# A change to a kernel

A Trainium2 kernel in Tile. Each change is traced through the code before it is run; then its result is given, and at the end why.

## The inputs

From the reference program:

~~~python
D_MODEL = 1024
BATCH = 1
SEQ = 512
DEPTH = 2
Q_BLOCK = 128
LN_EPS = 1e-5
RMS_EPS = 1e-5
N_BUCKETS = 32
MAX_DISTANCE = 2048
N_BIAS_COLS = 16
A_HEADS = 4
A_QK = 64
A_V = 128
B_PAIRS = ((128, 1), (512, 4), (2048, 16))
B_HEADS = 4
B_DIM = 64
C_HEADS = 8
C_KV_GROUPS = 2
C_DIM = 64
CMP_LEN = 32
CMP_STRIDE = 16
CMP_HIDDEN = 256
SLC_BLOCK = 64
SLC_TOP_N = 16
SLC_Q_CHUNK = 32
WIN_SIZE = 512
D_HEADS = 8
D_Q_LORA = 384
D_KV_LORA = 256
D_NOPE = 64
D_ROPE = 32
D_V = 64
ROPE_THETA = 10000.0
D_FF = 2816
CONV_W = 3
EVEN_SPLITS = (2 * A_HEADS * A_QK, 2 * A_HEADS * A_QK, A_HEADS * A_V, len(B_PAIRS) * 3 * B_HEADS * B_DIM)
EVEN_IN = sum(EVEN_SPLITS)
EVEN_OUT = A_HEADS * A_V + B_HEADS * B_DIM
ODD_SPLITS = (C_HEADS * C_DIM, 3 * 2 * C_KV_GROUPS * C_DIM, 3 * C_HEADS, D_Q_LORA, D_KV_LORA, D_ROPE)
ODD_IN = sum(ODD_SPLITS)
ODD_OUT = C_HEADS * C_DIM + D_HEADS * D_V
N_MIXERS = 2
N_LRU = (DEPTH + 1) // 2
N_RET = DEPTH // 2
D_RNN = 3 * D_MODEL // 2
CONV_W_2 = 4
def setup_inputs(seed=0):
    out = dict(first_inputs(seed))
    for name, value in second_inputs(seed + 1).items():
        if name != "x":
            out[name + "_2"] = value
    return out
def setup_inputs(seed=0):
    import zlib
    import numpy as np
    out = dict(_drawn_inputs(seed))
    spreads = {}
    factors = {'ev_lambda': 6.4,
     'ev_subln': 3.508,
     'od_q_norm': 8.0,
     'od_kv_norm': 8.0,
     'ffn_conv_b': 5.13,
     'lru_b_a_2': 8.0,
     'lru_b_x_2': 7.3,
     'od_cmp_pe': 5.679}
    for name, (base, spread) in spreads.items():
        noise = np.random.default_rng([zlib.crc32(name.encode()), seed]).standard_normal(out[name].shape)
        drawn = base * np.exp(spread * noise) if base else spread * noise
        out[name] = jnp.asarray(drawn.astype(out[name].dtype))
    for name, factor in factors.items():
        out[name] = (out[name] * factor).astype(out[name].dtype)
    return out
~~~

## The kernel

This version passes the check below. Parts that the changes do not touch are left out, as marked.

~~~python
import math
from collections import deque
from contextlib import ExitStack
import numpy as np
import concourse.bass as bass
import concourse.tile as tile
from concourse import mybir
from concourse.masks import make_identity
F32 = mybir.dt.float32
F32R = mybir.dt.float32r
AF = mybir.ActivationFunctionType
ALU = mybir.AluOpType
AX = mybir.AxisListType
ADD, SUB, MUL, MAX, MIN = ALU.add, ALU.subtract, ALU.mult, ALU.max, ALU.min
# ... lines 15 to 17 left out
BIG = 3.0e38
# ... lines 19 to 29 left out
def run(gen):
    for _ in gen:
# ... lines 32 to 62 left out
def start(gen, n):
    for _ in range(n):
        yield next(gen)
def pipeline(steps, stages, ready=None):
    depth = max(k for _, k in stages)
# ... lines 68 to 81 left out
class Core:
# ... lines 83 to 85 left out
    def __init__(self, ctx, tc, io):
        self.tc, self.nc, self.io = tc, tc.nc, io
        nc = tc.nc
        self.V, self.A, self.G, self.T = nc.vector, nc.scalar, nc.gpsimd, nc.tensor
# ... lines 90 to 116 left out
    def fr(self, *tiles):
        for t in tiles:
            kind, k, _ = self.where.pop(id(t))
            self.free[kind].append(k)
# ... lines 121 to 124 left out
    def ps(self, kind="mm"):
        q = self.kinds[kind]
        b = q[0]
        q.rotate(-1)
        return self.pp.tile([128, 512], F32, tag=f"bank{b}", name=self.name("p"))
    def unit(self, srcs, zero=0):
        self.units.append({"srcs": srcs, "left": 0, "tile": None, "zero": zero})
        return len(self.units) - 1
    def piece(self, u, view, a, b, direct=False):
        self.units[u]["left"] += 1
        self.plist.append((u, view, a, b, direct))
    def pump(self, split=True):
        while True:
# ... lines 138 to 151 left out
            if split and n < len(self.plist) and self.room():
                u, view, a, b, direct = self.plist[n]
                raw = self.units[u]["tile"]
                if raw is not None:
                    src = view(raw)
                    if direct:
                        self.live.append((u, src, None))
                    else:
                        self.live.append((None,) + self.split_piece(src, a, b))
# ... lines 161 to 169 left out
    def split_piece(self, src, a, b):
# ... lines 171 to 175 left out
        else:
# ... lines 177 to 179 left out
            for c in (0, m):
                s = self.al(F32R), self.al(F32R)
                slots.append(s)
                hi, lo = (t[:, :m * b].rearrange("p (a b) -> p a b", a=m) for t in s)
                parts.append((hi, lo, src[:, c:c + m]))
# ... lines 185 to 203 left out
    def get(self, n=1):
        for _ in range(self.held):
# ... lines 206 to 217 left out
    def mm3(self, out, lhs, rhs, start, stop):
        (lh, ll), (rh, rl) = lhs, rhs
        mm = self.T.matmul
        mm(out, lh, rh, start=start, stop=False)
        mm(out, lh, rl, start=False, stop=False)
        mm(out, ll, rh, start=False, stop=stop)
    step = 8
    def fm(self, ps, piece, kc=8, t0=0, t1=S):
        wh, wl = piece
        for k in range(kc):
            self.mm3(ps[:, t0:t1], (wh[:, k], wl[:, k]), (self.xh[:, k, t0:t1], self.xl[:, k, t0:t1]),
# ... lines 229 to 231 left out
    def fms(self, evacs, split=0):
        n = 0
        if split:
            self.flush(1)
            self.extra, self.eager = 0, False
            ws = self.get(split)
            pss = [self.ps() for _ in ws]
            for t0 in (0, 256):
                for k, (w, p) in enumerate(zip(ws, pss)):
# ... lines 241 to 254 left out
    def tm(self, lhs, kpers, n, done, tail=3, pack=False, kind="mm", before=None, extra=2, middle=None):
        if pack:
            two = [self.ps(kind), self.ps(kind)]
            pss = [two[i // 2][:, (i % 2) * 256:(i % 2) * 256 + n] for i in range(4)]
        else:
            two = [self.ps(kind) for _ in range(4)]
            pss = [p[:, :n] for p in two]
        K = sum(kpers)
        k0 = 0
        for j in range(len(kpers) - tail):
            (wh, wl), = self.get()
            for k in range(kpers[j]):
                if before:
                    before(k0 + k)
                for i in range(4):
                    self.mm3(pss[i], lhs(k0 + k, i), (wh[:, k], wl[:, k]), k0 + k == 0 and not (pack and i % 2),
# ... lines 271 to 273 left out
        if tail:
            self.extra = extra
            ws = self.get(tail)
            for i in range(4):
                k = k0
                for j, (wh, wl) in enumerate(ws):
                    if middle and i == 3 and j == MID[tail]:
                        middle()
                    for q in range(kpers[len(kpers) - tail + j]):
                        self.mm3(pss[i], lhs(k, i), (wh[:, q], wl[:, q]), k == 0, k == K - 1)
                        k += 1
                done(i, pss[i])
                yield (k - k0) * 3 * 216 * n // 512
        else:
            for i in range(4):
                if not pack:
                    done(i, pss[i])
        if pack:
            for h in range(2):
                done(h, two[h])
    def two_scores(self, outs, q, tiles, k, widths):
        for j, (a, b) in enumerate(((0, 0), (0, 1), (1, 0))):
            for e in range(2):
                r = slice(64 * e, 64 * e + 64)
                i, n = tiles[e], widths[e]
                self.T.matmul(outs[e][:, :n], q[a][r, i * 128:i * 128 + 128], k[b][r, :n], start=j == 0, stop=j == 2)
    def split(self, hi, lo, src, scale=None):
        if scale is None:
            self.A.copy(hi, src)
            self.V.tensor_tensor(lo, src, hi, op=SUB)
        else:
            self.A.activation(hi, src, AF.Copy if isinstance(scale, float) else AF.Identity, scale=scale)
            self.V.scalar_tensor_tensor(lo, src, scale, hi, op0=MUL, op1=SUB)
# ... lines 307 to 312 left out
    def to_xt(self, i, halves):
        for b in range(2):
            p = self.ps()
            for c in range(4):
                self.T.transpose(p[:, c * 128:(c + 1) * 128], halves[b][:, c * 128:(c + 1) * 128], self.ident)
            pv = p.rearrange("p (c t) -> p c t", c=4)
            t = slice(i * 128, (i + 1) * 128)
            self.split(self.xh[:, 4 * b:4 * b + 4, t], self.xl[:, 4 * b:4 * b + 4, t], pv)
    def rstd(self, out, var, scale, eps):
        self.A.activation(out, var, AF.Sqrt, bias=self.eps[eps], scale=scale)
        self.V.reciprocal(out, out)
    def residual(self, i, half, ps, alpha=ALPHA):
# ... lines 325 to 329 left out
    def layer_norm(self, i, gb, st):
# ... lines 331 to 337 left out
        self.A.activation(rs, mv[:, 1:2], AF.Sqrt, bias=self.eps[1e-5], scale=1.0)
# ... lines 339 to 341 left out
        self.A.activation(b, b, AF.Identity, scale=rs, bias=nb)
# ... lines 343 to 352 left out
    def rms_pre(self, i, g):
# ... lines 354 to 356 left out
        xs = self.xhalves(i)
        for b in range(2):
            self.A.activation(h[b], xs[b], AF.Square, accum_out=ss[:, b:b + 1])
        yield
        self.V.tensor_tensor(rs, ss[:, 0:1], ss[:, 1:2], op=ADD)
        self.A.activation(rs, rs, AF.Sqrt, bias=self.eps[1e-6], scale=1.0 / D)
        yield
        self.V.reciprocal(rs, rs)
        self.A.activation(h[1], xs[1], AF.Copy, scale=rs)
        self.G.tensor_tensor(h[1], h[1], g[:, 512:], op=MUL)
        self.V.scalar_tensor_tensor(h[0], xs[0], rs, g[:, :512], op0=MUL, op1=MUL)
# ... lines 368 to 370 left out
        self.pending.append((i, later))
# ... lines 372 to 375 left out
    def tail(self, i, norm, late):
        if i == 0:
            self.norms = []
        self.norms.append(norm)
# ... lines 380 to 391 left out
    def setup(self):
# ... lines 393 to 409 left out
        self.onehot = [self.al() for _ in range(3)]
# ... lines 411 to 414 left out
    def biases(self):
        nc = self.nc
        flat = self.dp.tile([16, 1536], F32, name="flat")
        for c, oh in enumerate(self.onehot):
            p = self.ps()
            self.T.matmul(p[:16], self.tbl, oh[:33], start=True, stop=True)
# ... lines 421 to 435 left out
    def param_rows(self):
# ... lines 437 to 447 left out
        for l in range(2):
# ... lines 449 to 451 left out
            ends.append(n)
# ... lines 453 to 456 left out
        ends.append(n)
# ... lines 458 to 462 left out
        ends.append(n)
        self.row_ends = ends
    def params(self):
# ... lines 466 to 468 left out
        for s, e in enumerate(ends):
            self.T.transpose(p[:, s * 128:s * 128 + e], rv[:e, s], self.ident[:e, :e])
        for s, e in enumerate(ends):
            self.V.tensor_copy(self.par[:, s, :e], p[:, s * 128:s * 128 + e])
        self.fr(rows)
    def mixer0_weights(self):
# ... lines 475 to 483 left out
        def qk(hp):
            us = []
            for base in (0, 512):
                us.append(self.unit([(lambda r, m=m: r.rearrange("p (k m n) -> p k m n", k=8, m=2)[:, :, m],
# ... lines 488 to 522 left out
    def mixer0(self):
        io, A, V, G, T = self.io, self.A, self.V, self.G, self.T
# ... lines 525 to 537 left out
        va = [self.ps("v") for _ in range(4)]
# ... lines 539 to 541 left out
        def values(*pairs):
            for j, i in pairs:
                wh, wl = self.live[j][1:]
                c = slice(i * 128, i * 128 + 128)
                for q in range(2):
                    k = 2 * j + q
                    self.mm3(va[i], (self.xh[:, k, c], self.xl[:, k, c]), (wh[:, q], wl[:, q]), k == 0, k == 7)
# ... lines 549 to 580 left out
        for j in range(2):
            V.tensor_tensor_reduce(out=lp[:, 256:320], in0=lp[:, 128 * j:128 * j + 64], in1=lp[:, 128 * j + 64:128 * j + 128],
                                   scale=1.0, scalar=0.0, op0=MUL, op1=ADD, accum_out=le[:, j:j + 1])
# ... lines 584 to 610 left out
        def dB(st):
# ... lines 612 to 615 left out
            for m in range(2):
                x = al()
                V.tensor_tensor_reduce(out=x[:, :nk], in0=st["s"][m][:, :nk], in1=strips[h][:, 384 - 128 * i:384 - 128 * i + nk],
                                       scale=-1.0, scalar=BIG, op0=ADD, op1=MIN, accum_out=nm[:, m:m + 1])
                A.activation(x[:, :nk], x[:, :nk], AF.Exp, scale=-1.0, bias=nm[:, m:m + 1], accum_out=st["den"][:, m:m + 1])
                st["p"].append(x)
# ... lines 622 to 631 left out
        def dT(st):
            p = st["t"] = self.ps("t")
            for k in range(st["i"] + 1):
                T.transpose(p[:, k * 128:k * 128 + 128], st["p"][0][:, k * 128:k * 128 + 128], self.ident)
# ... lines 636 to 640 left out
        def dD(st):
# ... lines 642 to 645 left out
            for k in range(i + 1):
                T.matmul(o[:, i * 128:i * 128 + 128], st["pt"][:, k * 128:k * 128 + 128], va[k][:, h * 128:h * 128 + 128],
# ... lines 648 to 662 left out
        def diff_end():
# ... lines 664 to 670 left out
            for h in range(4):
                p = self.ps("t")
                for j in range(4):
                    T.transpose(p[:, j * 128:j * 128 + 128], oa[h][:, j * 128:j * 128 + 128], self.ident)
# ... lines 675 to 677 left out
                A.activation(hi, p, AF.Copy, scale=g08)
# ... lines 679 to 685 left out
        def hv(p):
            rows = {}
            def done(h, ps):
                rows[h] = al()
                A.copy(rows[h], ps)
            yield from self.tm(v_lhs, [4, 4], 256, done, tail=0, pack=True)
# ... lines 692 to 703 left out
        def hq_evac(p, hc, ps):
            d = PD[p]
            z = Z[p, hc] = al()
            A.activation(z.rearrange("p (r j) -> p r j", r=d), perm(ps, d), AF.Copy, scale=0.125)
# ... lines 708 to 723 left out
        def scores(hc):
            pair_strips(hc)
            a, b = pst[hc]
            for p in range(3):
# ... lines 728 to 730 left out
                x = [(al(), al()) if p == 0 else al() for _ in range(2)]
                rows = slice(0, 64), slice(64, 128)
                if p == 0:
                    for i in range(4):
                        ps = [self.ps("s") for _ in range(2)]
                        k0, n = max(i - 1, 0) * 128, 256 if i else 128
                        for hd, r in enumerate(rows):
                            T.matmul(ps[hd][:, :n], z[r, i * 128:i * 128 + 128], kb[r, k0:k0 + n], start=True, stop=True)
                        for hd in range(2):
                            t, c = ((1, 256), (0, 0), (0, 256), (1, 0))[i]
                            V.tensor_tensor_reduce(out=x[hd][t][:, c:c + n], in0=ps[hd][:, :n],
                                                   in1=a[:, hd * 256 + 256 - n:hd * 256 + 256],
                                                   scale=1.0, scalar=-BIG, op0=ADD, op1=MAX,
                                                   accum_out=mst[:, 0, i, 2 * hc + hd:2 * hc + hd + 1])
                        yield 800
                else:
                    ps = [self.ps("s") for _ in range(2)]
                    for i in range(4):
                        c = slice(i * 128, i * 128 + 128)
                        for hd, r in enumerate(rows):
                            T.matmul(ps[hd][:, c], z[r, c], kb[r, c], start=True, stop=True)
# ... lines 752 to 766 left out
        def blocks(h):
            x0, x1 = SS[0, h]
            out = []
            for i in range(4):
                t, c = ((x1, 256), (x0, 0), (x0, 256), (x1, 0))[i]
                if i:
                    out.append((0, t, c, i - 1, i))
                    c += 128
                out.append((0, t, c, i, i))
            for p in (1, 2):
                for i in range(4):
                    out.append((p, SS[p, h], i * 128, i, i))
# ... lines 779 to 786 left out
        def exps(hc):
            hs = (2 * hc, 2 * hc + 1)
            for h in hs:
                for p, i, t, c, n in parts(h):
                    j = 4 * min(p, 1) + i
                    A.activation(t[:, c:c + n], t[:, c:c + n], AF.Exp, bias=nmx[hc][:, j, h % 2:h % 2 + 1],
# ... lines 793 to 801 left out
        def probs(hc):
# ... lines 803 to 811 left out
            for g in range(0, n + 2 * AHEAD, 2):
                if g < n:
                    ps = self.ps("t")
                    m = min(2, n - g)
                    for q in range(2 * m):
                        _, t, c, _, _ = bl[q // m][g + q % m]
                        T.transpose(ps[:, q * 128:q * 128 + 128], t[:, c:c + 128], self.ident)
                    pt = al()
                    (A.copy if g % 4 else V.tensor_copy)(pt[:, :m * 256], ps[:, :m * 256])
                    ahead.append((pt, m))
                if g >= 2 * AHEAD:
                    pt, m = ahead.popleft()
                    for q in range(m):
                        b = g - 2 * AHEAD + q
                        p, _, _, vi, i = bl[0][b]
                        for e in range(2):
                            c = (vi % 2) * 256 + hs[e] * 64
                            T.matmul(ocol(slice(64 * e, 64 * e + 64), p, i), vb[p, vi // 2][:, c:c + 64],
# ... lines 830 to 870 left out
    def out_proj(self, lhs, kpers, gb, alpha=ALPHA, after=None, side=None, before=None, tail=3, extra=2):
        st = [self.sm([128, 2, 6], tag="st") for _ in range(4)]
# ... lines 873 to 878 left out
        def norm(i, p):
# ... lines 880 to 884 left out
            else:
                self.pending.append((i, lambda: self.to_xt(i, self.xhalves(i))))
        run(self.tm(lhs, kpers, 512, lambda i, p: self.tail(i, norm(i, p), True), tail=tail, extra=extra,
                    middle=lambda: self.middle(0 if after else 1)))
    def shared(self, hc, stat, out, op):
        T, V, A = self.T, self.V, self.A
        hs = slice(2 * hc, 2 * hc + 2)
        V.tensor_tensor(stat[:, 1, :, hs], stat[:, 1, :, hs], stat[:, 2, :, hs], op=op)
        m = [self.al() for _ in range(2)]
        for p in range(2):
            ps = self.ps("t")
            for i in range(4):
                T.transpose(ps[:2, i * 128:i * 128 + 128], stat[:, p, i, hs], self.ident)
# ... lines 898 to 904 left out
        ps = self.ps("t")
        for p in range(2):
            src = m[0][:2].rearrange("p (j r) -> p r j", r=4)
            for i in range(4):
                c = 2 * (4 * p + i)
                x = src[:, i] if p else m[0][:2, i * 128:i * 128 + 128]
                T.transpose(ps[:, c:c + 2], x, self.ident[:2, :2])
        o = out.rearrange("p a b -> p (a b)")
        if op == MAX:
            A.activation(o, ps[:, :16], AF.Copy, scale=-1.0)
# ... lines 915 to 938 left out
    def ffn(self, l, rms=False):
        A, V, al, fr = self.A, self.V, self.al, self.fr
# ... lines 941 to 944 left out
        def g_evac(c, p):
            acc = al()
            w = [par[:, t * 22 + c:t * 22 + c + 1] for t in range(3)]
            A.activation(acc, p, AF.Identity, scale=w[2], bias=par[:, 66 + c:67 + c])
# ... lines 949 to 1016 left out
    def mixer1(self):
        io, A, V, G, T = self.io, self.A, self.V, self.G, self.T
# ... lines 1019 to 1033 left out
        xs = lambda k, i: (self.xh[:, k, i * 128:i * 128 + 128], self.xl[:, k, i * 128:i * 128 + 128])
        zc = {}
        def cmp_evac(t, p):
            for g in range(2):
                z = zc[t, g] = al()
                r = slice(64 * g, 64 * g + 64)
# ... lines 1040 to 1042 left out
        def ks_evac(br, p):
            for g in range(2):
                r, o = slice(64 * g, 64 * g + 64), slice(64 - 64 * g, 128 - 64 * g)
# ... lines 1046 to 1048 left out
        w1 = [[al() for _ in range(8)] for _ in range(2)]
        first = self.fms([lambda p, t=t, f=f: f(t, p) for f in (cmp_evac, ks_evac) for t in range(2)], split=4)
        for n, _ in enumerate(first):
# ... lines 1052 to 1060 left out
        def windows(t):
# ... lines 1062 to 1069 left out
            zps.append(zp)
        def compress():
            p = self.ps()
            for j in range(16):
                c = 256 * (j % 2)
                for t in range(2):
                    T.matmul(p[64 * t:64 * t + 64, :256], zps[t][:, j].rearrange("p a b -> p (a b)"),
                             w1[t][j // 2][:, c:c + 256], start=j == 0, stop=j == 15)
            fr(*zps, *w1[0], *w1[1])
            hid.append(al())
            A.activation(hid[0][:, :256], p[:, :256], AF.Gelu_apprx_tanh)
        def transposed():
            p = self.ps()
            for k in range(2):
                T.transpose(p[:, 128 * k:128 * k + 128], hid[0][:, 128 * k:128 * k + 128], self.ident)
            V.tensor_copy(hid[0][:, 256:], p[:, :256])
        def compressed(t):
            h = hid[0]
            p = self.ps()
            for k in range(2):
                c = 256 + 128 * k + 64 * t
                hk = h[:, c:c + 64]
                if t == 0:
                    T.matmul(p[:, :64], w2[:, t, k], hk, start=k == 0, stop=k == 1)
                else:
                    T.matmul(p[:64, :64], hk, w2[:, t, k, :64], start=k == 0, stop=k == 1)
# ... lines 1096 to 1108 left out
        def cq_done(i, p):
            A.activation(gates[:, i], p[:, :24], AF.Tanh, scale=0.5)
# ... lines 1111 to 1122 left out
        run(self.tm(xs, [2] * 4, 408, cq_done, tail=0))
        V.tensor_scalar(gates, gates, 0.5, 0.5, op0=MUL, op1=ADD)
        run(self.tm(xs, [2] * 4, 288, ck_done, tail=0))
# ... lines 1126 to 1140 left out
        def q_evac(c, p):
            qraw[c] = al()
            A.activation(qraw[c], p, AF.Copy, scale=0.125)
        lat = {}
        def latent(c):
            src, b, g = (cq, c, 1 + c) if c < 3 else (ck, c - 3, 1 + c)
            p = self.ps()
            for i in range(4):
                T.transpose(p[:, i * 128:i * 128 + 128], src[i][:, b * 128:b * 128 + 128], self.ident)
# ... lines 1150 to 1154 left out
        def scores(c):
# ... lines 1156 to 1159 left out
            for i in range(4):
                T.matmul(p[:, i * 128:i * 128 + 128], qraw[c][:, i * 128:i * 128 + 128], BD[:, c // 2], start=True, stop=True)
# ... lines 1162 to 1187 left out
        run(self.tm(xs, [4, 4], 256, vs_done, tail=0, pack=True))
# ... lines 1189 to 1195 left out
        def queries(b):
            run(self.tm(lx(0), [2, 1], 384, lambda i, p: A.activation(qt[:, i, 384 * b:384 * b + 384], p, AF.Copy, scale=96 ** -0.5), tail=0))
# ... lines 1198 to 1218 left out
        tmp = [al() for _ in range(4)]
# ... lines 1220 to 1227 left out
        def values(i, kind):
            p = self.ps(kind)
            for k in range(2):
                self.mm3(p, lx(3)(k, i), (vh[:, k], vl[:, k]), k == 0, k == 1)
# ... lines 1232 to 1240 left out
        def weights(g):
            p = self.ps("x")
            for i in range(4):
                T.transpose(p[:, i * 128:i * 128 + 128], sc[:, i, 4 * g:4 * g + 4].rearrange("p h c -> p (h c)"), self.ident)
            pc.append(al())
# ... lines 1246 to 1250 left out
        def sB(st):
# ... lines 1252 to 1254 left out
            for e, i in enumerate(st["i"]):
                nk = 128 * i + 128
                x = al()
                V.tensor_tensor_reduce(out=x[:, :nk], in0=st["s"][e][:, :nk], in1=st["bias"][e][:, 384 - 128 * i:384 - 128 * i + nk],
                                       scale=-1.0, scalar=BIG, op0=ADD, op1=MIN, accum_out=nm[:, e:e + 1])
                A.activation(x[:, :nk], x[:, :nk], AF.Exp, scale=-1.0, bias=nm[:, e:e + 1], accum_out=st["den"][:, e:e + 1])
                st["p"].append(x)
            if st["last"]:
                fr(*st["free"]())
        def sB2(st):
            r = self.sm([128, 2], tag="r")
            V.reciprocal(r, st["den"])
            for e, i in enumerate(st["i"]):
# ... lines 1268 to 1272 left out
        def sT(st):
            st["t"] = []
            for e, i in enumerate(st["i"]):
                p = self.ps("t")
                for k in range(i + 1):
                    T.transpose(p[:, k * 128:k * 128 + 128], st["p"][e][:, k * 128:k * 128 + 128], self.ident)
                st["t"].append(p)
            fr(*st["p"])
        def sE(st):
            st["pt"] = [al(), al()]
            for e, i in enumerate(st["i"]):
                nk = 128 * i + 128
                (A.copy if e else V.tensor_copy)(st["pt"][e][:, :nk], st["t"][e][:, :nk])
        def sD(st):
            if st["first"]:
                self.o_acc = self.ps(st["bank"])
                if st["cmp"] is not None:
                    for e in range(2):
                        T.matmul(self.o_acc[64 * e:64 * e + 64], st["cmp"][e], pc[st["g"]], start=True, stop=False)
            o = self.o_acc
            for k in range(max(st["i"]) + 1):
                for e, i in enumerate(st["i"]):
                    if k <= i:
                        T.matmul(o[64 * e:64 * e + 64, i * 128:i * 128 + 128], st["v"](k, e), st["pt"][e][:, k * 128:k * 128 + 128],
# ... lines 1297 to 1308 left out
        def prep(h, which, kind="x"):
            src = (qt, kt)[which]
            p = self.ps(kind)
            for i in range(4):
                T.transpose(p[:96, i * 128:i * 128 + 128], src[:, i, 96 * h:96 * h + 96], self.ident)
            prepped.append((h, which, p))
# ... lines 1315 to 1326 left out
        def mA(st):
# ... lines 1328 to 1337 left out
            for e, i in enumerate(st["i"]):
# ... lines 1339 to 1341 left out
                c = slice(i * 128, i * 128 + 128)
                self.mm3(p[:, :ns], (q[0][:96, c], q[1][:96, c]), (k[0][:96, :ns], k[1][:96, :ns]), True, True)
                st["s"].append(p)
# ... lines 1345 to 1364 left out
        for hp in range(4):
            for n, i in enumerate(PAIRS):
                steps.append(dict(hp=hp, n=n, i=i, gate=None, bias=(causal, causal), first=n == 0, last=n == 3, y=4 + hp,
# ... lines 1368 to 1386 left out
        def cA(st):
            hp, n, br = st["hp"], st["n"], st["br"]
            st["bias"] = [strips[hp][:, 512 * e:512 * e + 512] for e in range(2)]
            st["s"] = []
            kk = KS[br, hp // 2]
            for e, i in enumerate(st["i"]):
                p = self.ps("s")
                ns = max(128 * i + 128, 256)
                for j, q in enumerate(qs[hp, e]):
                    T.matmul(p[:, :ns], q[:, i * 128:i * 128 + 128], kk[:, :ns], start=j == 0, stop=j == 1)
                st["s"].append(p)
# ... lines 1398 to 1407 left out
        for hp in range(4):
            g = hp // 2
            for n, i in enumerate(PAIRS):
                for br in range(2):
                    steps.append(dict(
# ... lines 1413 to 1428 left out
    def out_proj_rms(self, lhs, kpers, g, after=None, before=None, store=None, tail=3, extra=2):
        A, V, al, fr = self.A, self.V, self.al, self.fr
# ... lines 1431 to 1441 left out
        def norm(i, p):
# ... lines 1443 to 1450 left out
            A.activation(rs, rs, AF.Sqrt, bias=self.eps[1e-6], scale=1.0 / D)
# ... lines 1452 to 1454 left out
            for h, (x, q) in enumerate(((xa, oa), (xb, t))):
# ... lines 1456 to 1464 left out
    BDP = ((0, 0), (0, 1), (1, 0), (1, 1), (1, 2), (2, 1), (2, 2))
# ... lines 1466 to 1469 left out
    def lru_weights(self):
        io = self.io
        w = io["lru_w_in_2"][0].rearrange("(k p) n -> p k n", p=128)
        def ins(j0, j1):
            js = self.lru_order(j0, j1)
            for n in range(0, len(js), 2):
                u = self.unit([(lambda r, m=m: r.rearrange("p (k m n) -> p k m n", k=8, m=2)[:, :, m],
                                w[:, :, D_RNN * g + 128 * j:D_RNN * g + 128 * j + 128]) for m, (g, j) in enumerate(js[n:n + 2])])
                for m in range(2):
                    self.piece(u, lambda r, m=m: r.rearrange("p (k m n) -> p k m n", k=8, m=2)[:, :, m], 8, 128)
        def gates(grp):
            srcs = []
            for m, nm in enumerate(("lru_w_a_2", "lru_w_x_2")):
                for b in range(4):
                    parts = [(max(96 * b, 128 * c), min(96 * b + 96, 128 * c + 128)) for c in range(3)]
                    for ci in range(3):
                        for co in range(3):
                            (r0, r1), (n0, n1) = parts[ci], parts[co]
                            if r0 < r1 and n0 < n1:
                                c = 896 * m + 128 * self.BDP.index((co, ci)) + n0 - 128 * co
                                srcs.append((lambda r, c=c, r0=r0, r1=r1, n0=n0, n1=n1, ci=ci: r[r0 - 128 * ci:r1 - 128 * ci, c:c + n1 - n0],
                                             io[nm][0, 4 * grp + b, r0 - 96 * b:r1 - 96 * b, n0 - 96 * b:n1 - 96 * b]))
            u = self.unit(srcs, zero=1792)
            for m in range(2):
                self.piece(u, lambda r, m=m: r[:, 896 * m:896 * m + 896].rearrange("p (k n) -> p k n", k=7), 7, 128)
        ins(0, 4)
        for grp in range(4):
            gates(grp)
            ins(3 * grp + 4, min(3 * grp + 7, 12))
        self.tm_weights(io["lru_w_out_2"][0], 12)
    def lru_params(self):
        A, V = self.A, self.V
        par = self.par[:, 2]
        sp = self.decays = self.const.tile([128, 2, 12], F32, name="sp")
        hb = self.hb = self.const.tile([128, 24], F32, name="hb")
        V.tensor_scalar(hb, par[:, 60:84], 0.5, None, op0=MUL)
        lam = par[:, 84:96]
        t = [self.sm([128, 12], tag=f"sp{j}", bufs=1) for j in range(4)]
        V.tensor_scalar(t[0], lam, -1.0, None, op0=MUL)
        V.tensor_tensor(t[1], t[0], lam, op=MAX)
        A.activation(t[1], t[1], AF.Exp, scale=-1.0)
        V.tensor_scalar(t[2], t[1], 2.0, None, op0=ADD)
        V.reciprocal(t[2], t[2])
        V.tensor_tensor(t[1], t[1], t[2], op=MUL)
        V.tensor_tensor(t[2], t[1], t[1], op=MUL)
        V.memset(t[3], 1.0 / 17)
        for n in (15, 13, 11, 9, 7, 5, 3, 1):
            V.tensor_tensor(t[3], t[3], t[2], op=MUL)
            V.tensor_scalar(t[3], t[3], 1.0 / n, None, op0=ADD)
        V.tensor_tensor(t[3], t[3], t[1], op=MUL)
        V.tensor_scalar(t[3], t[3], 2.0, None, op0=MUL)
        V.tensor_scalar(t[0], t[0], 0.0, None, op0=MAX)
        V.tensor_tensor(t[0], t[0], t[3], op=ADD)
        V.tensor_scalar(sp[:, 0], t[0], 4.0, None, op0=MUL)
        V.tensor_scalar(sp[:, 1], t[0], -4.0, None, op0=MUL)
    def lru(self):
        A, V, G, T = self.A, self.V, self.G, self.T
        al, fr = self.al, self.fr
        par = self.par[:, 2]
        self.banks({"mm": range(8)})
        post = self.bcast(self.io["norm_post_2"][0])
        pre = self.bcast(self.io["norm_pre_2"][1])
        sp, hb = self.decays, self.hb
        yT = {}
        xc, xs, sg = {}, {}, {}
        late = []
        def xb_evac(j, p):
            acc = xc[j] = al()
            w = [par[:, 12 * k + j:12 * k + j + 1] for k in range(4)]
            A.activation(acc, p, AF.Identity, scale=w[3], bias=par[:, 48 + j:49 + j])
            for k in (2, 1, 0):
                d = 3 - k
                V.scalar_tensor_tensor(acc[:, d:], p[:, :S - d], w[k], acc[:, d:], op0=MUL, op1=ADD)
            late.append(j)
        def split_xc():
            while late:
                j = late.pop()
                hi, lo = al(F32R), al(F32R)
                self.split(hi, lo, xc[j])
                xs[j] = hi, lo
        def gate_evac(j, p):
            s = sg[j] = al()
            A.activation(s, p, AF.Tanh, scale=0.5)
            V.scalar_tensor_tensor(s, s, 1.0, p, op0=ADD, op1=MUL)
        def ins(j0, j1, split=0):
            def evac(g, j, p):
                split_xc()
                (xb_evac, gate_evac)[g](j, p)
            return self.fms([lambda p, g=g, j=j: evac(g, j, p) for g, j in self.lru_order(j0, j1)], split=split)
        a, tt, uu = {}, {}, {}
# ... lines 1560 to 1576 stand in the diff
                A.activation(a2, a[j], AF.Square)
                V.scalar_tensor_tensor(tr, a2, 1.0, tr, op0=ADD, op1=MUL)
                V.scalar_tensor_tensor(u, u, 1.0, xc[j], op0=ADD, op1=MUL)
                fr(a2, xc[j])
                tt[j], uu[j] = tr, u
            for j in js:
                fr(*xs[j])
        def scans(js):
            for j in js:
                A.activation(tt[j], tt[j], AF.Sqrt)
            yield
            for j in js:
                V.scalar_tensor_tensor(tt[j], uu[j], 0.5, tt[j], op0=MUL, op1=MUL)
                V.tensor_tensor_scan(uu[j], a[j], tt[j], 0.0, op0=MUL, op1=ADD)
                V.scalar_tensor_tensor(uu[j], uu[j], 0.5, sg[j], op0=MUL, op1=MUL)
                hi, lo = al(F32R), al(F32R)
                self.split(hi, lo, uu[j])
                yT[j] = hi, lo
                fr(tt[j], uu[j], a[j], sg[j])
                yield
        run(ins(0, 4, SPL))
        self.pool_lo = True
        side = iter(())
        for grp in range(4):
            js = range(3 * grp, 3 * grp + 3)
            gates(js)
            side = chain(side, scans(js))
            for n, _ in enumerate(ins(3 * grp + 4, min(3 * grp + 7, 12))):
                if n in ((0, 1, 3, 5) if grp < 2 else LSTEPS):
                    next(side)
        self.out_proj_rms(lambda k, i: [t[:, i * 128:i * 128 + 128] for t in yT[k]], [2] * 6, post, lambda i: self.rms_pre(i, pre),
                          before=lambda k: next(side, None))
        for y in yT.values():
            fr(*y)
        fr(post, pre)
    def ret_weights(self):
        w = self.io["ret_w_in_2"][0].rearrange("(k p) n -> p k n", p=128)
        for h in range(4):
            for base in (0, 1024):
                u = self.cols(w, base + 256 * h, 256)
                for q in range(2):
                    self.piece(u, lambda r, q=q: r.rearrange("p (k n) -> p k n", k=8)[:, :, q * 128:q * 128 + 128], 8, 128)
            for base in (2048, 4096):
                for k0 in (0, 4):
                    u = self.cols(w, base + 512 * h, 512, k0, 4)
                    for q in (0, 2):
                        self.piece(u, lambda r, q=q: r.rearrange("p (k n) -> p k n", k=4)[:, q:q + 2], 2, 512)
        self.tm_weights(self.io["ret_w_out_2"][0], 16)
    def ret(self):
        A, V, G, T = self.A, self.V, self.G, self.T
        al, fr = self.al, self.fr
        self.banks({"mm": range(8)})
        post = self.bcast(self.io["norm_post_2"][1])
        rot = [al(), al()]
        for j in range(2):
            self.nc.sync.dma_start(rot[j], self.io["rot"][j])
        xs = lambda k, i: (self.xh[:, k, i * 128:i * 128 + 128], self.xl[:, k, i * 128:i * 128 + 128])
        y = {}
        yT = {}
        def turn(c):
            if c >= 16 or c in yT:
                return
            h = c // 4
            p = self.ps("x")
            for i in range(4):
                T.transpose(p[:, i * 128:i * 128 + 128], y[h, i][:, 128 * (c % 4):128 * (c % 4) + 128], self.ident)
            hi, lo = al(F32R), al(F32R)
            self.split(hi, lo, p)
            yT[c] = hi, lo
            if c % 4 == 3:
                for i in range(4):
                    fr(y.pop((h, i)))
        for h in range(4):
            decay = al()
            self.nc.sync.dma_start(decay, self.io["decay"][h])
            qk = {}
            half = {}
            def rotary(w, c, p):
                half[c] = p
                if c == 0:
                    return
                t = [al() for _ in range(4)]
                for d, (x, r) in zip(t, ((0, 0), (1, 1), (1, 0), (0, 1))):
# ... lines 1660 to 1672 left out
            run(self.tm(xs, [2] * 4, 512, v_done, tail=0))
            st = []
            for k in range(4):
                q0 = min(128 * k, 256)
                p = self.ps()
                for c in range(2):
                    self.mm3(p[:, q0:], [t[:, 128 * k:128 * k + 128] for t in qk[1, c]], [t[:, q0:] for t in qk[0, c]], c == 0, c == 1)
# ... lines 1680 to 1685 left out
                st.append((hi, lo))
# ... lines 1687 to 1690 left out
            def gate_done(i, p):
                s = sg[i] = al()
                A.activation(s, p, AF.Tanh, scale=0.5)
                V.scalar_tensor_tensor(s, s, 1.0, p, op0=ADD, op1=MUL)
            run(self.tm(xs, [2] * 4, 512, gate_done, tail=0))
# ... lines 1696 to 1700 left out
            for i in range(4):
                p = self.ps()
                for k in range(i + 1):
                    c = 128 * (i - k)
                    self.mm3(p, [t[:, c:c + 128] for t in st[k]], vv[k], k == 0, k == i)
# ... lines 1706 to 1718 left out
        def store(i, h):
            c = slice(512 * h, 512 * h + 512)
# ... lines 1721 to 1740 left out
        row = np.where((dist >= 0) & (dist <= most) & (dist % every == 0), bucket(dist * d), 32)
# ... lines 1742 to 1756 left out
def body(tc, io, out, stages=range(6)):
    with ExitStack() as ctx:
# ... lines 1759 to 1772 left out
        if stages[0] < 4:
            for i in range(4):
                k.pending.append((i, lambda i=i: k.to_xt(i, k.xhalves(i))))
# ... lines 1776 to 1789 left out
def kernel(**inputs):
# ... lines 1791 to 1796 left out
    for n, a in given.items():
        arrays[f"in_{n}_dram"] = a
        io[n] = nc.dram_tensor(f"in_{n}_dram", a.shape, mybir.dt.from_np(a.dtype), kind="ExternalInput").ap()
# ... lines 1800 to 1804 left out
~~~

## The check

Each version is built for the chip and then run in the instruction-level simulator with its race detector on. The run must end, and the outputs must be finite and agree with the reference within bounds. A version can fail by a data race, a semaphore race, a deadlock, NaN or inf, wrong values, a read of memory that it has not written, or a refusal by the build. The simulator fills memory that was never written with NaN and refuses most reads of bytes that still belong to an earlier tile. Tile gives a tile its slot at its first write; tiles of one tag take their slots in the order in which the code first writes them, while other ready work may be reordered; a deadlock over slots is found when the kernel is built.

## Change 1, to the kernel above

~~~diff
--- before.py
+++ after.py
@@ -1560,17 +1560,22 @@
         def gates(js):
             split_xc()
             ws = self.get(2)
+            pss = [[self.ps() for _ in ws] for _ in js]
             for c, j in enumerate(js):
-                pss = []
-                for wh, wl in ws:
-                    p = self.ps()
-                    use = [(n, ci) for n, (co, ci) in enumerate(self.BDP) if co == c]
-                    for q, (n, ci) in enumerate(use):
-                        self.mm3(p, (wh[:, n], wl[:, n]), xs[js[ci]], q == 0, q == len(use) - 1)
-                    pss.append(p)
+                for p, (wh, wl) in zip(pss[c], ws):
+                    n = self.BDP.index((c, c))
+                    self.mm3(p, (wh[:, n], wl[:, n]), xs[j], True, False)
+            for pair, done in ((((0, 1), (1, 0)), (0,)), (((1, 2), (2, 1)), (1, 2))):
+                for g, w in enumerate(ws):
+                    for q, (x, y) in enumerate(((0, 0), (0, 1), (1, 0))):
+                        for e, (co, ci) in enumerate(pair):
+                            r = slice(64 * e, 64 * e + 64)
+                            T.matmul(pss[co][g], w[x][r, self.BDP.index((co, ci))], xs[js[ci]][y][r], start=False,
+                                     stop=q == 2 and co in done)
+            for c, j in enumerate(js):
                 tr, a[j], u = al(), al(), al()
-                A.activation(tr, pss[0], AF.Tanh, scale=0.5, bias=hb[:, j:j + 1])
-                A.activation(u, pss[1], AF.Tanh, scale=0.5, bias=hb[:, 12 + j:13 + j])
+                A.activation(tr, pss[c][0], AF.Tanh, scale=0.5, bias=hb[:, j:j + 1])
+                A.activation(u, pss[c][1], AF.Tanh, scale=0.5, bias=hb[:, 12 + j:13 + j])
                 A.activation(a[j], tr, AF.Exp, scale=sp[:, 1, j:j + 1], bias=sp[:, 1, j:j + 1])
                 A.activation(tr, tr, AF.Tanh, scale=sp[:, 0, j:j + 1], bias=sp[:, 0, j:j + 1])
                 a2 = al()
~~~

### Trace

1. The diff, hunk by hunk.
- New line `pss = [[self.ps() for _ in ws] for _ in js]`: six PSUM tiles [128, 512] F32 of kind "mm", tags `bank{b}`, requested before any matmul.
- First loop: only the diagonal block `BDP.index((c, c))` goes through `mm3`, with start True and stop False.
- New loop: off-diagonal blocks as direct `T.matmul` on 64 partitions, `r` = 0:64 or 64:128, `start=False`, into `pss[co][g]`.
- The two Tanh activations move to a third loop and read `pss[c][0]`, `pss[c][1]`. The rest of that loop body is unchanged.

2. Are there enough banks for six live tiles? `lru` sets `self.banks({"mm": range(8)})` and `ps` takes `q[0]` and rotates. With b the head of the queue, the tiles get b..b+5 mod 8: `pss[0]` = b, b+1; `pss[1]` = b+2, b+3; `pss[2]` = b+4, b+5. Six calls among eight banks give six distinct tags. The old code also made six calls per `gates`, in the same (c, g) order, so later rotation is unchanged.

3. Can a slot wait close a cycle? The earlier holders of those tags come from the preceding `ins(...)`. Their readers, `xb_evac` and `gate_evac`, are traced before `gates` and need nothing from it. The later holders come from the next `ins`, and they wait on the Tanh reads of the third loop. Those reads depend only on the matmuls of this call. Each tag is still first written in allocation order: the diagonal loop writes (0,0), (0,1), (1,0) and on to (2,1). The dependences all point backwards.

4. Which rows of each off-diagonal block are non-zero? In `lru_weights.gates`, `(r0, r1), (n0, n1) = parts[ci], parts[co]`, and the data lands at partitions `r0 - 128 * ci : r1 - 128 * ci` of block `BDP.index((co, ci))`. The partitions are the input rows of chunk ci.
- b=0, rows 0..96: chunk 0 only.
- b=1, rows 96..192: chunk 0 part (96,128), chunk 1 part (128,192). For (co=0, ci=1) the partitions are 0..64. For (co=1, ci=0) they are 96..128.
- b=2, rows 192..288: chunk 1 part (192,256), chunk 2 part (256,288). For (co=1, ci=2) the partitions are 0..32. For (co=2, ci=1) they are 64..128.
- b=3, rows 288..384: chunk 2 only.

5. Do the slices `r` cover those rows?
- First pair: e=0 is (0,1), block 1, r = 0:64, needed 0..64. e=1 is (1,0), block 2, r = 64:128, needed 96..128.
- Second pair: e=0 is (1,2), block 4, r = 0:64, needed 0..32. e=1 is (2,1), block 5, r = 64:128, needed 64..128.
Every needed range lies inside its slice. The dropped halves were zero in the unit (`zero=1792` = 2 × 896 columns), so the sums lose only zero terms. The extra rows 64..96 of block 2 and 32..64 of block 4 are zero fill as well. `w[x]` and `xs[...]` are whole pieces written by the split, so every byte read has a writer.

6. The hi/lo products. `(x, y)` runs (0,0), (0,1), (1,0), so the products are wh·xh, wh·xl, wl·xh, the three terms of `mm3`. `w` is the pair `(wh, wl)`, `xs[j]` is `(hi, lo)`, and `js[ci]` indexes a `range`. Shapes: lhsT `w[x][r, n]` is [64, 128], rhs `xs[..][y][r]` is [64, 512], out is [128, 512], one bank. Both operands start at the same partition, 0 or 64. The Trainium skill, TensorE: Matmul & The Clock Gate, requires the row position to match the operands' start partition at 0, 32, 64 or 96, which holds.

7. Start and stop flags per tile.
- `pss[0][g]`: diagonal with start, then (0,1), with stop at q=2 since 0 is in `(0,)`.
- `pss[1][g]`: diagonal with start, then (1,0) with no stop since 1 is not in `(0,)`, then (1,2) with stop at q=2.
- `pss[2][g]`: diagonal with start, then (2,1), with stop at q=2.
Each tile has one start, first, and one stop, last. The diagonal writes all 128 partitions × 512 columns, so all bits are set before the adds. A start on one tile clears only its own bank, and step 2 gave six banks, so no open group loses its bits.

8. Can two row tiles write one bank at once? The Trainium skill, PSUM — Partial Sum Buffer, states that two TensorE writes from different row tiles of one tiling mode into one bank × quadrant collide. The PE sequence is traced with T(co,g) for the tile and L/H for rows 0:64 / 64:128.
- Pair one, g=0: T(0,0)L, T(1,0)H, three times.
- Pair one, g=1: T(0,1)L, T(1,1)H, three times.
- Pair two, g=0: T(1,0)L, T(2,0)H, three times.
- Pair two, g=1: T(1,1)L, T(2,1)H, three times.
Adjacent instructions always target different banks, including the seam T(1,1)H then T(1,0)L. But `pss[1][g]` is written from rows H in pair one and from rows L in pair two, both on all four quadrants.

9. What orders those two writes? In program order, the last T(1,0)H is matmul 6 of the 24 and the first T(1,0)L is matmul 13. For g=1 they are 12 and 19. Six matmuls stand between. Under Tile, two TensorE instructions get queue order only, with no semaphore, and two row tiles writing one bank is the stated exception to that being enough. The TensorE page gives matmuls in-order start and in-order end, which does not say that 13 starts after 6 ends. Occupancy gives more: matmul 13 uses rows L after 7, 9, 11 used them, and 8, 10, 12 follow 6 on rows H. Whether an intervening same-row matmul counts as a separation, the Trainium skill does not say. The interleaving also rests on issue order: the chains of different tiles have no data edge between them.

10. Do the printed lines hold a tile written by both row halves without a full-row matmul or a reader between? `two_scores` and `scores` give each row half its own tile: `outs[e]`, `ps[hd]`. `compress` and `sD` split output partitions, which are column tiles. The writes into `pss[1][g]` by H and then L are the only place where one bank takes both row tiles within one open group. No wait and no read of that tile lies between them.

11. Remaining places. The Tanh reads come after the tile's last matmul by a read-after-write edge. `fr(*xs[j])` stays after all uses. `al()` counts per trip are unchanged, so SBUF does not grow. The weights from `get(2)` are held until the next `get`.

12. Weighing. Values, flags, shapes, banks and slots check out in steps 2 to 7. One fault candidate remains: banks b+2 and b+3 are written from rows 64:128 and later from rows 0:64, ordered only by the PE queue. It arises on the first `gates` call, js = 0..2. The six intervening matmuls may separate the writes in time, so a pass is quite possible. No printed line supplies a semaphore between the two row tiles, so the forecast is a PSUM bank conflict reported as a race.

Verdict before the run: it fails with a data race (chance of passing: 44 in 100).

### Result

The version failed with a data race.

~~~text
PsumBankConflict: PSUM bank conflict (core 0): PE WRITE(p2107_11720) and the earlier PE WRITE(p2107_11720) both use PSUM bank 6, partitions 0-31, and nothing orders them: the earlier instruction is PE instruction #7017 and engine PE is only synchronized with PE instructions through #6945. PSUM collision: two Tensor Engine matmuls from different row tiles (stationary operands at SBUF partitions 64 and 0, tiling mode 64x128) write the same PSUM bank quadrant (partitions 0-127 and 0-127) without ordering. The PE array runs different row tiles of one tiling mode concurrently; on trn2 this is NRT error 1004 (PSUM_COLLISION) at 4 or more fp32 columns per matmul and silently wrong sums at 1-2 columns.
Prior Instruction I-11747 :  PE Matmult out=[dt.float32@p2107_11720_set:[[512, 128], [1, 512]]] in=[dt.float32r@s2074_11501_set+32768:[[512, 64], [1, 512]], dt.float32r@lo2082_11569_set+57600:[[896, 64], [1, 128]]] start_tensor_calc=False stop_tensor_calc=False tile_size=(64, 128) tile_position=(64, 0) 
Current Instruction I-11754 :  PE Matmult out=[dt.float32@p2107_11720_set:[[512, 128], [1, 512]]] in=[dt.float32r@s2089_11634_set:[[512, 64], [1, 512]], dt.float32r@hi2081_11568_set+512:[[896, 64], [1, 128]]] start_tensor_calc=False stop_tensor_calc=False tile_size=(64, 128) tile_position=(0, 0) 
~~~

## Trying a fix

Steps 8 and 9 found it. The prior instruction is block (1, 0), `wl` on rows 64:128 (57600 = 64·896 + 256); the current one is block (1, 2) on rows 0:64, offset 512. Both write p2107. A repair must leave `pss[1][g]` one row half.

~~~diff
--- before.py
+++ after.py
@@ -1564,13 +1564,12 @@
             for c, j in enumerate(js):
                 for p, (wh, wl) in zip(pss[c], ws):
-                    n = self.BDP.index((c, c))
-                    self.mm3(p, (wh[:, n], wl[:, n]), xs[j], True, False)
-            for pair, done in ((((0, 1), (1, 0)), (0,)), (((1, 2), (2, 1)), (1, 2))):
-                for g, w in enumerate(ws):
-                    for q, (x, y) in enumerate(((0, 0), (0, 1), (1, 0))):
-                        for e, (co, ci) in enumerate(pair):
-                            r = slice(64 * e, 64 * e + 64)
-                            T.matmul(pss[co][g], w[x][r, self.BDP.index((co, ci))], xs[js[ci]][y][r], start=False,
-                                     stop=q == 2 and co in done)
+                    for q, ci in enumerate(((0,), (1, 2), (2, 1))[c]):
+                        n = self.BDP.index((c, ci))
+                        self.mm3(p, (wh[:, n], wl[:, n]), xs[js[ci]], q == 0, c == 2 and q == 1)
+            for g, w in enumerate(ws):
+                for q, (x, y) in enumerate(((0, 0), (0, 1), (1, 0))):
+                    for e, (co, ci) in enumerate(((0, 1), (1, 0))):
+                        r = slice(64 * e, 64 * e + 64)
+                        T.matmul(pss[co][g], w[x][r, self.BDP.index((co, ci))], xs[js[ci]][y][r], start=False, stop=q == 2)
             for c, j in enumerate(js):
                 tr, a[j], u = al(), al(), al()
~~~

Blocks (1, 2) and (2, 1) now run on all 128 rows, before the row tiles. After that `pss[0][g]` takes only rows 0:64 and `pss[1][g]` only rows 64:128, so within one `gates` call no bank sees two row tiles of one mode. Full-row writes followed by a row tile already stood in the failing version and drew no message. Each tile keeps one start and one stop, and tile counts stay. Rounding changes only by order of addition. Chance of passing: 88 in 100.

The patched version passed the check.

The run confirms that no PSUM bank conflict is left and that the values agree; the patched version was not run on a chip. The patch cures the fault. It gives up the side-by-side pair (1, 2) and (2, 1), whose 12 row-tiled matmuls per `gates` call become 12 full-row ones; the pair (0, 1) and (1, 0) stays. "A repair must leave `pss[1][g]` one row half" is too strong: a semaphore between the halves would also order them.

## Why change 1 failed

The deciding rule comes from the message and from the Trainium skill, PSUM — Partial Sum Buffer: two TensorE writes from different row tiles of one tiling mode into one bank × quadrant need ordering by software. Before the change every block went through `mm3` on all 128 rows, so no bank in `gates` took two row tiles. `scores` in `mixer0` uses 64-row slices safely because each half has its own tile, `ps[hd]`. On a chip an overlap would give status 1004.

The trace in hindsight. Steps 8 and 9 decided it, and they hold. The message's instructions lie 7 apart, which fits matmuls 6 and 13 and equally 12 and 19.

Step 3 is false in "depend only on the matmuls of this call": the Tanh activations also read `hb` and write `al()` tiles. This did not affect the outcome. Step 3 is also too narrow about the holders. If `lru_order`, which is left out, gives two entries per j, each `ins` between two `gates` calls makes at most six `ps` calls on eight banks. Some tags then pass directly from one `gates` call to the next. Their readers still come earlier in the code, so the dependences still point backwards.

The result settles step 9's doubt for the checker: six intervening matmuls do not count as ordering. For the chip the runs leave it open. Step 5's zero fill and split writers, and step 11's hold on `get(2)`, rested on left-out lines; the patched version still leaves out the zero halves of (0, 1) and (1, 0), and its values passed. Step 12's "first `gates` call" is likely, but the message does not name the call.

To carry over. When a change cuts matmuls to 64-row or 32-row slices so that they run side by side, list for each PSUM bank and quadrant the start partition of every such matmul that writes it. Two writes to one bank and quadrant from different row tiles of one tiling mode, such as 64-row matmuls from partitions 0 and 64, need more than queue order between them. Without it they are reported as a bank conflict, here even with six other matmuls in between.
